# A change to a kernel

A Trainium2 kernel in raw Bass. Each change is traced through the code before it is run; then its result is given, and at the end why.

## The inputs

From the reference program:

~~~python
D_MODEL = 1024
BATCH = 1
SEQ = 512
DEPTH = 1
PLE_DIM = 256
NSA_HEADS = 8
NSA_GROUPS = 2
NSA_HPG = NSA_HEADS // NSA_GROUPS
HEAD_DIM = 64
CMP_LEN = 32
CMP_STRIDE = 16
CMP_HIDDEN = 256
SEL_LEN = 64
SEL_TOP = 16
WINDOW = 512
Q_BLOCK = 128
FORCE_SCORE = 1e4
CONV_CH = 512
CONV_WIDTH = 31
D_FF = 2816
FFN_CONV_WIDTH = 3
EPS = 1e-6
NEG = -1e30
NSA_Q = NSA_HEADS * HEAD_DIM
NSA_KV = 3 * 2 * NSA_GROUPS * HEAD_DIM
NSA_GATE = 3 * NSA_HEADS
CONV_IN = 2 * CONV_CH
MERGE = 2 * D_MODEL
N_IN = NSA_Q + NSA_KV + NSA_GATE + CONV_IN + MERGE
IN_SPLITS = (NSA_Q, NSA_Q + NSA_KV, NSA_Q + NSA_KV + NSA_GATE, NSA_Q + NSA_KV + NSA_GATE + CONV_IN)
DEPTH_2 = 2
N_MIXERS = 2
N_HEADS = 16
HEAD_DIM_2 = D_MODEL // N_HEADS
CONV_WIDTH_2 = 3
D_FF_2 = 4 * D_MODEL
N_ATTN = (DEPTH_2 + 1) // 2
N_CONV = DEPTH_2 // 2
RMS_EPS = 1e-6
NEG_INF = -1e30
_drawn_inputs = setup_inputs
def setup_inputs(seed=0):
    out = dict(first_inputs(seed))
    for name, value in second_inputs(seed + 1).items():
        if name != "x":
            out[name + "_2"] = value
    return out
def setup_inputs(seed=0):
    import zlib
    import numpy as np
    out = dict(_drawn_inputs(seed))
    spreads = {}
    factors = {'cmp_pos_k': 64.0,
     'cmp_pos_v': 8.0,
     'conv_b': 2.876,
     'conv_ln_b': 5.488,
     'b_conv_out': 3.117,
     'ffn_conv_b': 2.696,
     'g_ple': 5.619}
    for name, (base, spread) in spreads.items():
        noise = np.random.default_rng([zlib.crc32(name.encode()), seed]).standard_normal(out[name].shape)
        drawn = base * np.exp(spread * noise) if base else spread * noise
        out[name] = __import__('jax').numpy.asarray(drawn.astype(out[name].dtype))
    for name, factor in factors.items():
        out[name] = (out[name] * factor).astype(out[name].dtype)
    return out
~~~

## The kernel

This version passes the check below. Parts that the changes do not touch are left out, as marked.

~~~python
import math
from contextlib import ExitStack
import numpy as np
import concourse.bass as bass
from concourse import mybir
P = 128
S = 512
D = 1024
DC = D // P
HD = 64
NEG = -1e30
EPS = 1e-6
RAW = 3
RING = 3
ROT = 7
NB = 7
UW = 1024
CONV_TAPS = 31
PAD = CONV_TAPS - 1
CT = 4
NC1 = 31
NCP = 32
# ... lines 23 to 28 stand in the diff
F32 = mybir.dt.float32
F32R = mybir.dt.float32r
# ... lines 31 to 34 left out
def layout_units():
    u, at = 0, {}
    def stage(name, n):
# ... lines 38 to 51 stand in the diff
    for kind, p in ffn_order(len(FF1_PARTS)):
        stage(f"ffn_{kind}{p}", 2 * FF1_PARTS[p] if kind == "up" else 8)
    stage("ple0", 10)
    stage("forget", 1)
    stage("fox", 24)
    stage("fox_out", 8)
    for kind, p in ffn_order(len(FF2_PARTS)):
        stage(f"mlp1_{kind}{p}", 8)
    stage("ple1", 10)
    stage("conv3", 24)
    stage("conv3_out", 8)
    for kind, p in ffn_order(len(FF2_PARTS)):
        stage(f"mlp2_{kind}{p}", 8)
# ... lines 65 to 70 stand in the diff
    U = layout_units()
    return U["pairs"] + 5 * (p - 1) if p else U["q0"]
def ffn_order(parts):
    order = [("up", 0)]
    for p in range(1, parts):
        order += [("up", p), ("down", p - 1)]
# ... lines 77 to 93 stand in the diff
        if u not in embeds:
            bank[u] = at % ROT
# ... lines 96 to 98 left out
        bank[u] = u % 2
# ... lines 100 to 104 left out
    before, holder = {}, {}
    for u in sorted(bank):
# ... lines 107 to 112 stand in the diff
FOX_AHEAD = 16
# ... lines 114 to 120 left out
    for u0 in sorted(groups):
# ... lines 122 to 132 left out
NVEC = _n
def build(nc, x_in, p_in, weights, vectors, out):
    U = layout_units()
    GROUPS = group_sizes()
    BANK, BANK_BEFORE = bank_table()
    SLOT_DONE = slot_table(GROUPS)
    with ExitStack() as ctx:
        def sb(name, shape, dt=F32, scope=ctx):
            tile = scope.enter_context(nc.sbuf_tensor(name, shape, dt))
            rest = -(-(-math.prod(shape[1:]) // 8) * 8) % LINE
            if rest:
                scope.enter_context(nc.sbuf_tensor(name + "_rest", [P, rest], F32))
            return tile
        def sem(name):
            return ctx.enter_context(nc.semaphore(name))
        w_raw = sb("w_raw", [P, RAW, UW])
        w_hi = sb("w_hi", [P, RING, UW], F32R)
        w_lo = sb("w_lo", [P, RING, UW], F32R)
        X = sb("resid", [P, DC, S])
        xg_hi = sb("xg_hi", [P, DC, S], F32R)
        xg_lo = sb("xg_lo", [P, DC, S], F32R)
        R = sb("inv_rms", [P, 1, S])
        with ExitStack() as sel:
            prob_s = sb("prob_s", [P, 2, 1280], scope=sel)
        sq = sb("sq", [P, 2, S])
        sq_sum = sb("sq_sum", [P, 1, S])
        T = sb("tile_a", [P, 2, S])
        T2 = sb("tile_b", [P, 2, S])
        vec = sb("vec", [P, NVEC])
        ident = sb("ident", [P, P])
# ... lines 163 to 166 left out
        ones = sb("ones", [P, P])
# ... lines 168 to 170 left out
        eps_col = sb("eps_col", [P, 1])
        rms_c = sb("rms_c", [P, 2, QB])
        token = sb("token", [P, 14])
        head_sel = sb("head_sel", [P, 8])
        m1 = ExitStack()
        conv_acc = sb("conv_acc", [P, CT, S], scope=m1)
        with ExitStack() as early:
            sb("before_glu", [P, S], scope=early)
            glu = sb("glu", [P, CT, PAD + S], scope=early)
# ... lines 180 to 182 left out
        with ExitStack() as early:
            cmask = sb("cmask", [P, QB, NCP], scope=early)
            own = sb("own", [2 * NC1, P], scope=early)
            causal = sb("causal", [P, P], scope=early)
            hid = sb("hid", [2 * NC1, 2, 2 * P], scope=early)
            hid_hi = sb("hid_hi", [P, 2, 2, 2 * NC1], F32R, early)
            hid_lo = sb("hid_lo", [P, 2, 2, 2 * NC1], F32R, early)
# ... lines 190 to 196 stand in the diff
            kk_lo = sb("kk_lo", [P, 2, S], F32R, att)
            vv_hi = sb("vv_hi", [P, 2, 2, QB, P], F32R, att)
            vv_lo = sb("vv_lo", [P, 2, 2, QB, P], F32R, att)
            kc_f = sb("kc_f", [P, NCP], scope=att)
            kc_hi = sb("kc_hi", [P, NCP], F32R, att)
            kc_lo = sb("kc_lo", [P, NCP], F32R, att)
            vc_f = sb("vc_f", [2 * NC1, P], scope=att)
            vc_hi = sb("vc_hi", [2 * NC1, P], F32R, att)
            vc_lo = sb("vc_lo", [2 * NC1, P], F32R, att)
            gates = sb("gates", [P, QB, 32], scope=att)
            q_hi = sb("q_hi", [P, 2, S], F32R, att)
            q_lo = sb("q_lo", [P, 2, S], F32R, att)
            prob_c = sb("prob_c", [P, 2, QB, 2, NC1], scope=att)
# ... lines 210 to 215 stand in the diff
        y_hi = sb("y_hi", [P, DC, S], F32R, m1)
# ... lines 217 to 251 left out
        ps = ctx.enter_context(nc.psum_tensor("ps", [P, 8, S], F32))
        w_loaded = [sem(f"w_loaded{s}") for s in range(RAW)]
        w_hi_ready = sem("w_hi_ready")
        w_ready = sem("w_ready")
        unit_done = sem("unit_done")
# ... lines 257 to 263 stand in the diff
            sem(f"norm_{n}") for n in ("ssq", "rms", "inverse", "broadcast", "r"))
        prep_hi, prep_lo = sem("prep_hi"), sem("prep_lo")
        post_t, post_x = sem("post_t"), sem("post_x")
        final_x = sem("final_x")
        def stage_sems(stage, *names):
            return {n: sem(f"{stage}_{n}") for n in names}
        s_glu = stage_sems("glu", "t", "sig", "pad")
        s_cmp = stage_sems("cmp", "dup", "blk", "hi", "lo", "gelu", "turned", "ghi", "glo", "out", "khi", "klo")
        s_kv = stage_sems("kv", "hi", "lo", "turned", "zero")
        s_gate = stage_sems("gate", "sig", "turned", "ready")
        s_mrg = stage_sems("merge", "sig", "conv")
# ... lines 275 to 280 left out
        s_fg = stage_sems("forget", "dve", "act")
# ... lines 282 to 285 left out
        def vcol(name, i, n=1):
            return vec[:, ds(i + VEC[name], n)]
# ... lines 288 to 293 left out
        def _(sp):
            def load(u):
                slot = u % RAW
                if u >= RAW:
                    sp.wait_ge(w_ready, u - RAW + 1)
# ... lines 299 to 312 stand in the diff
                sp.dma_start(out[:, m:m + 1, :], X[:, m:m + 1, :]).then_inc(out_stored, 16)
            sp.wait_ge(out_stored, 16 * DC)
        @block.gpsimd
        def _(pool):
            pool.memset(ident[:], 0.0).then_inc(c_pool, 1)
# ... lines 318 to 341 left out
            def low(u):
                slot = u % RING
                pool.wait_ge(w_hi_ready, u + 1)
                pool.tensor_tensor(w_lo[:, slot, :], w_raw[:, u % RAW, :], w_hi[:, slot, :].bitcast(F32),
                                   ALU.subtract).then_inc(w_ready, 1)
            def add_squares(n, m0, m1):
                for m in range(m0, m1):
                    pool.wait_ge(squared, DC * (n - 1) + m + 1)
# ... lines 350 to 356 stand in the diff
                    low(u)
# ... lines 358 to 372 left out
        def _(pe):
            def three(o, w, x, wl, xl, start, stop):
                pe.matmul(o, w, x, start=start, stop=False)
                pe.matmul(o, w, xl, start=False, stop=False)
                return pe.matmul(o, wl, x, start=False, stop=stop)
            def wblock(u, k):
                return w_hi[:, u % RING, k * P:(k + 1) * P], w_lo[:, u % RING, k * P:(k + 1) * P]
            def weights_here(u):
                pe.wait_ge(w_ready, u + 1)
# ... lines 382 to 395 left out
            def unit(u, xh=xg_hi, xl=xg_lo, n=DC, ready=None):
                part(u, 0, n, xh, xl, n, ready)
            def group(u0, k0, k1, xh=xg_hi, xl=xg_lo, ready=None, tiles=None):
                size = GROUPS[u0]
                for k in range(k0, k1):
                    if ready is not None:
# ... lines 402 to 408 stand in the diff
                        wh, wl = wblock(u, pos)
                        mm = three(ps[:, BANK[u0 + t], :], wh, xh[:, k, :], wl, xl[:, k, :], k == 0, k == DC - 1)
                        if k == DC - 1:
                            mm.then_inc(unit_done, 1)
# ... lines 413 to 427 left out
            def group_and_norm(u0, n, ready):
                size = GROUPS[u0]
                group(u0, 0, DC - 1, ready=ready)
                group(u0, DC - 1, DC, ready=ready, tiles=(0, size - 3))
# ... lines 432 to 469 stand in the diff
            for half in range(2):
                wh, wl = wblock(uu, half)
                three(ps[:, 4, 0:2 * NC1], wh, hid_hi[:, 0, half, :], wl, hid_lo[:, 0, half, :], half == 0, half == 1)
            for half in range(2):
                cols = slice(2 * P + half * P, 2 * P + (half + 1) * P)
# ... lines 475 to 491 stand in the diff
                n = (qi + 1) * P
                qs = slice(qi * P, n)
# ... lines 494 to 558 left out
            def values(b, kb):
# ... lines 560 to 566 stand in the diff
            for j in range(9):
                b = j - 1
                for i in range(QB):
# ... lines 570 to 575 left out
                    elif i == 0:
                        pe.wait_ge(s_ln["sum"], 3)
                        pe.wait_ge(A1["exps"], 64)
# ... lines 579 to 584 stand in the diff
                        elif b:
                            values(b - 1, QB - 1)
# ... lines 587 to 807 left out
        def _(dve):
            def scaled(u, out, done=bank_free):
                dve.wait_ge(unit_done, u + 1)
                dve.tensor_tensor(out, ps[:, BANK[u]:BANK[u] + 1, :], R[:], ALU.mult).then_inc(done, 1)
            def bank(u):
                return ps[:, BANK[u]:BANK[u] + 1, :]
            def low(out, x, hi, done):
                dve.tensor_tensor(out, x, hi.bitcast(F32), ALU.subtract).then_inc(done, 1)
# ... lines 816 to 833 left out
            for n, key in enumerate(("exps", "lo", "olo", "probs")):
                dve.memset(token[:, n + 1:n + 2], 0.0).then_inc(A2[key], CREDIT)
            dve.memset(token[:, 9:10], 0.0).then_inc(s_mrg["sig"], CREDIT)
            dve.wait_ge(c_dve, 1)
            for t in (vv_hi, vv_lo):
                for hd in range(2):
                    other = t[:, hd, :, :, (1 - hd) * HD:(2 - hd) * HD].rearrange("p a b c -> p (a b) c")
# ... lines 841 to 847 stand in the diff
                    add_square(1, m)
# ... lines 849 to 891 stand in the diff
                        o = blk[:, kv, 8 * half:8 * half + 8, g * NC1:(g + 1) * NC1]
# ... lines 893 to 935 stand in the diff
            def query_low(p):
# ... lines 937 to 953 stand in the diff
            def normalise(A, e, i, par, st, pr, qi, gate=None):
# ... lines 955 to 967 left out
            def head_normalise(A, s, qi, st, probs, gate=None):
# ... lines 969 to 971 left out
                for hd in range(2):
                    row = probs[:, hd, P_OFF[qi]:P_OFF[qi] + (qi + 1) * P]
                    dve.tensor_scalar(row, row, st[:, 2, hd, qi:qi + 1], None if gate is None else gate(hd), ALU.mult,
                                      ALU.bypass if gate is None else ALU.mult).then_inc(A["probs"], 1)
# ... lines 976 to 982 stand in the diff
                    query_low(counted[1])
# ... lines 984 to 1025 left out
            def ln_add(ct):
                dve.wait_ge(s_mrg["conv"], (ct + 1) * CONV_TAPS)
                if ct > 1:
                    dve.wait_ge(s_ln["sum"], ct - 1)
                x = conv_acc[:, 0, :] if ct == 1 else ln_sum[:]
                dve.tensor_tensor(ln_sum[:], x, conv_acc[:, ct, :], ALU.add).then_inc(s_ln["sum"], 1)
            def ln_squares(ct):
                dve.wait_ge(s_ln["sq"], ct + 1)
                if ct == 0:
                    dve.tensor_copy(T[:, 1, :], sq[:, 0, :]).then_inc(s_ln["acc"], 1)
                else:
                    dve.wait_ge(s_ln["acc"], ct)
                    dve.tensor_tensor(T[:, 1, :], T[:, 1, :], sq[:, ct % 2, :], ALU.add).then_inc(s_ln["acc"], 1)
            acc4 = [conv_acc[:, ct, :] for ct in range(CT)]
# ... lines 1040 to 1055 stand in the diff
                        head_normalise(A1, QB * j + i, i, stat, (prob_s, prob_w)[br],
                                       lambda hd: gates[:, i, 8 * (1 + br) + 4 * hd + p:8 * (1 + br) + 4 * hd + p + 1])
                    if b >= 0:
                        if i == 0 and b % 2:
                            cmp_low(b // 2)
# ... lines 1061 to 1068 stand in the diff
                            dve.tensor_tensor(acc4[ct], acc4[ct], ps[:, 2, :], ALU.subtract).then_inc(s_ln["cent"], 1)
                    elif j == 8 and i < 3:
# ... lines 1071 to 1157 left out
                def add(m):
                    if m:
                        add_square(norm_n + 1, m)
# ... lines 1161 to 1294 left out
                def add(m):
                    dve.wait_ge(post_t, DC * k + m + 1)
                    dve.tensor_tensor(X[:, m:m + 1, :], X[:, m:m + 1, :], after[m % 2], ALU.add).then_inc(post_x, 1)
# ... lines 1298 to 1364 left out
        def _(act):
            def copy_hi(out, x, done, scale=1.0):
                act.activation(out, x, ACT.Copy, scale=scale).then_inc(done, 1)
            split = [0]
            def highs(n):
                for u in range(split[0], min(n, U["end"])):
                    if u >= RING:
                        name, count = SLOT_DONE[u - RING]
                        act.wait_ge(group_used if name == "group_used" else unit_done, count)
                    act.wait_ge(w_loaded[u % RAW], 16 * (u // RAW + 1))
                    act.activation(w_hi[:, u % RING, :], w_raw[:, u % RAW, :], ACT.Copy).then_inc(w_hi_ready, 1)
                split[0] = max(split[0], min(n, U["end"]))
            def bank(u):
                return ps[:, BANK[u]:BANK[u] + 1, :]
            def taken(u):
                act.wait_ge(bank_free, u + 1)
            def square_in_bank(n, x, m):
                if m > 1:
                    act.wait_ge(summed, (DC - 1) * (n - 1) + m - 1)
                act.activation(sq_sum[:] if m == 0 else ps[:, NB:NB + 1, :], x, ACT.Square).then_inc(squared, 1)
            def square(n, m):
                if m > 2:
                    act.wait_ge(summed, (DC - 1) * (n - 1) + m - 2)
                act.activation(sq_sum[:] if m == 0 else sq[:, m % 2:m % 2 + 1, :], X[:, m:m + 1, :], ACT.Square).then_inc(squared, 1)
            def prep_high(m, g):
                act.activation(xg_hi[:, m:m + 1, :], X[:, m:m + 1, :], ACT.Copy, scale=g).then_inc(prep_hi, 1)
            def norm_root(n):
                act.wait_ge(ssq_done, n)
                act.activation(rms_c[:, 0, :], ps[:, NB, 0:QB], ACT.Sqrt, bias=eps_col[:]).then_inc(rms_done, 1)
# ... lines 1394 to 1462 stand in the diff
                               bias=st[:, 0, par, qi:qi + 1], accum_out=st[:, 1, par, qi:qi + 1]).then_inc(A["exps"], 1)
            def turned_hi(A, e, b, pt, kb):
                act.wait_ge(A["turned"], e + 1)
# ... lines 1466 to 1496 left out
                act.activation(tiles, tiles, ACT.Sigmoid).then_inc(s_mrg["sig"], 1)
# ... lines 1498 to 1743 left out
def _pack(w, rows=None, cols=None):
    w = w if cols is None else w[:, cols]
    k, n = w.shape
    return w.reshape(k // P, P, n // P, P).transpose(2, 1, 0, 3).reshape(n // P, P, k)
def _full(t):
    return np.concatenate([t, np.zeros((*t.shape[:-1], UW - t.shape[-1]), t.dtype)], -1) if t.shape[-1] < UW else t
def _weights(a):
    U = layout_units()
    f = np.float32
    w_in = a["w_in"][0]
    kv0 = 4 * P
    gates0, conv0 = kv0 + 768, kv0 + 768 + 24
    merge0 = conv0 + 1024
    out = []
    def add(stage, t):
        assert len(out) == U[stage], stage
# ... lines 1760 to 1781 stand in the diff
    up, down = a["w_up"][0], a["w_down"][0]
# ... lines 1783 to 1805 left out
    for u0, n in group_sizes().items():
# ... lines 1807 to 1844 left out
~~~

## The check

Each version is built for the chip and then run in the instruction-level simulator with its race detector on. The run must end, and the outputs must be finite and agree with the reference within bounds. A version can fail by a data race, a semaphore race, a deadlock, NaN or inf, wrong values, a read of memory that it has not written, or a refusal by the build. The simulator fills memory that was never written with NaN and refuses most reads of bytes that still belong to an earlier tile.

## Change 1, to the kernel above

~~~diff
--- before.py
+++ after.py
@@ -23,6 +23,7 @@
 FF1_PARTS = (8, 8, 6)
 FF2_PARTS = (8, 8, 8, 8)
 QB = S // P
+X_PARTS = ((0, 1), (1, 2), (2, 4), (4, 6), (6, 8))
 P_OFF = (0, 128, 384, 768)
 CREDIT = 2
 LINE = 64
@@ -38,14 +39,13 @@
         nonlocal u
         at[name] = u
         u += n
-    stage("glu", 8)
     stage("cmp_in", 4)
-    stage("cmp_hidden", 8)
-    stage("keys", 2)
+    stage("glu", 4)
+    stage("hidden_k", 8)
+    stage("hidden_v", 8)
+    stage("q0", 1)
     stage("cmp_out", 1)
-    stage("values", 2)
     stage("gates", 1)
-    stage("q0", 1)
     stage("pairs", 19)
     stage("mix", 8)
     stage("w_out", 8)
@@ -65,6 +65,13 @@
     stage("ple2", 10)
     at["end"] = u
     return at
+def glu_unit(t):
+    U = layout_units()
+    return U["glu"] + t if t < 4 else U["hidden_k"] + 2 * (t - 4) + 1
+def hidden_unit(kv, i):
+    return layout_units()[("hidden_k", "hidden_v")[kv]] + 2 * i
+def kv_unit(n):
+    return layout_units()["hidden_v"] + 2 * n + 1
 def merge_unit(m):
     return layout_units()["pairs"] + m + min(m // 4 + 1, 3)
 def query_unit(p):
@@ -77,17 +84,21 @@
     return order + [("down", parts - 1)]
 def group_sizes():
     U = layout_units()
-    sizes = {"glu": 5, "w_out": 2, "ffn_up0": 4, "forget": 4, "fox_out": 2, "mlp1_up0": 5, "conv3": 5, "conv3_out": 3,
+    sizes = {"cmp_in": 5, "w_out": 2, "ffn_up0": 4, "forget": 4, "fox_out": 2, "mlp1_up0": 5, "conv3": 5, "conv3_out": 3,
              "mlp2_up0": 5}
     return {**{U[stage]: n for stage, n in sizes.items()}, U["ple1"] + 2: 5, U["ple2"] + 2: 5}
 def bank_table():
     U = layout_units()
     bank = {}
-    for u in range(U["glu"], U["cmp_hidden"]):
-        bank[u] = (u - U["glu"]) % ROT
-    for u in range(U["keys"], U["w_out"]):
-        if u != U["cmp_out"]:
-            bank[u] = u % 2
+    for i in range(4):
+        bank[U["cmp_in"] + i] = i
+    for t in range(8):
+        bank[glu_unit(t)] = (4, 5, 6, 0, 1, 2, 3, 0)[t]
+    for n in range(4):
+        bank[kv_unit(n)] = (1, 2, 3, 0)[n]
+    bank[U["q0"]], bank[U["gates"]] = 2, 0
+    for u in range(U["pairs"], U["w_out"]):
+        bank[u] = u % 2
     embeds = {U[f"ple{n}"] + i for n in range(3) for i in range(2)}
     at = 0
     for u in range(U["w_out"], U["forget"]):
@@ -107,6 +118,9 @@
         before[u] = holder.get(bank[u])
         holder[bank[u]] = u
     return bank, before
+EARLY_TAPS = 62
+EARLY_IDLE = 8
+LN_ADD = ((0, 1), (4, 0), (7, 3))
 NSA_FILL = [((2, 2),) * 4] + [((2, 2),) * 4, ((2, 2, 2), (2, 1), (2, 2), (2, 1))] * 4
 def nsa_made(j, i):
     return sum(sum(map(sum, phase)) for phase in NSA_FILL[:j]) + sum(map(sum, NSA_FILL[j][:i + 1]))
@@ -190,7 +204,6 @@
             kv_dup = sb("kv_dup", [P, 4, S], scope=early)
             blk = sb("blk", [P, 2, 16, 2 * NC1], scope=early)
             blk_hi = sb("blk_hi", [P, 2, 16, 2 * NC1], F32R, early)
-            blk_lo = sb("blk_lo", [P, 2, 16, 2 * NC1], F32R, early)
         merge = sb("merge", [P, 16, S], scope=m1)
         with ExitStack() as att:
             kk_hi = sb("kk_hi", [P, 2, S], F32R, att)
@@ -210,6 +223,8 @@
             c_stat = sb("c_stat", [P, 4, 2, QB], scope=att)
             prob_w = sb("prob_w", [P, 2, 1280], scope=att)
             stat = sb("stat", [P, 3, 2, QB], scope=att)
+            with ExitStack() as early:
+                blk_lo = sb("blk_lo", [P, 2, 16, 2 * NC1], F32R, early)
             pt_hi = sb("pt_hi", [P, 2, S], F32R, att)
             pt_lo = sb("pt_lo", [P, 2, S], F32R, att)
             ln_sum = sb("ln_sum", [P, S], scope=att)
@@ -257,7 +272,9 @@
         group_used = sem("group_used")
         bank_free = sem("bank_free")
         vec_loaded, p_loaded, out_stored = (sem(n) for n in ("vec_loaded", "p_loaded", "out_stored"))
-        x_loaded = [sem(f"x_loaded{c}") for c in range(DC // 2)]
+        x_loaded = [sem(f"x_loaded{c}") for c in range(len(X_PARTS))]
+        first_loaded, first_hi, first_ready = sem("first_loaded"), sem("first_hi"), sem("first_ready")
+        gain_loaded = sem("gain_loaded")
         c_pool, c_dve, c_act = sem("const_pool"), sem("const_dve"), sem("const_act")
         squared, summed = sem("squared"), sem("summed")
         ssq_done, rms_done, inv_done, bcast_done, r_done = (
@@ -299,14 +316,17 @@
                 sp.dma_start(w_raw[:, slot:slot + 1, :].rearrange("p a n -> p (a n)"),
                              weights[ds(u, 1)].rearrange("a p n -> (a p) n")).then_inc(w_loaded[slot], 16)
             def load_x(c):
-                sp.dma_start(X[:, 2 * c:2 * c + 2, :], x_in[:, 2 * c:2 * c + 2, :]).then_inc(x_loaded[c], 16)
+                a, b = X_PARTS[c]
+                sp.dma_start(X[:, a:b, :], x_in[:, a:b, :]).then_inc(x_loaded[c], 16)
             load_x(0)
-            sp.dma_start(vec[:], vectors).then_inc(vec_loaded, 16)
-            load(0)
+            sp.dma_start(w_raw[:, 0, UW // 2:UW], weights[0, :, UW // 2:UW]).then_inc(w_loaded[0], 16)
             load_x(1)
+            load(1)
             load_x(2)
             load_x(3)
-            for u in range(1, U["end"]):
+            load_x(4)
+            sp.dma_start(vec[:, DC:NVEC], vectors[:, DC:NVEC]).then_inc(vec_loaded, 16)
+            for u in range(2, U["end"]):
                 load(u)
             for m in range(DC):
                 sp.wait_ge(post_x, 5 * DC + m + 1)
@@ -350,7 +370,12 @@
                     if m > 1:
                         pool.wait_ge(summed, (DC - 1) * (n - 1) + m - 1)
                     pool.tensor_tensor(sq_sum[:], sq_sum[:], sq[:, m % 2:m % 2 + 1, :], ALU.add).then_inc(summed, 1)
-            u = 0
+            for half in range(2):
+                cols = slice(half * UW // 2, (half + 1) * UW // 2)
+                pool.wait_ge(first_hi if half == 0 else w_hi_ready, 1)
+                pool.tensor_tensor(w_lo[:, 0, cols], w_raw[:, 0, cols], w_hi[:, 0, cols].bitcast(F32),
+                                   ALU.subtract).then_inc(first_ready if half == 0 else w_ready, 1)
+            u = 1
             for n, u0, embed in ((5, U["forget"], False), (7, U["mlp1_up0"], False), (9, U["ple1"] + 2, True),
                                  (11, U["conv3"], False), (13, U["mlp2_up0"], False), (15, U["ple2"] + 2, True)):
                 while u < u0 + (2 if embed else 3):
@@ -402,7 +427,9 @@
                         ready(k)
                     for t in range(*(tiles or (0, size))):
                         u, pos = u0 + (k * size + t) // DC, (k * size + t) % DC
-                        if pos == 0:
+                        if u == 0 and pos == 0:
+                            pe.wait_ge(first_ready, 1)
+                        elif pos == (DC // 2 if u == 0 else 0):
                             weights_here(u)
                         if k == 0:
                             bank_here(u0 + t)
@@ -432,38 +459,56 @@
                 norm_sums(n)
                 group(u0, DC - 1, DC, tiles=(size - 3, size))
                 norm_spread(n)
+            pe.wait_ge(c_dve, 4)
+            for _ in range(EARLY_IDLE):
+                pe.matmul(ps[:, 0, 0:P], ones[:], ones[:], start=True, stop=True)
             pe.wait_ge(c_pool, 16)
-            pe.wait_ge(c_dve, 4)
-            u0 = U["glu"]
+            u0 = U["cmp_in"]
             group(u0, 0, 5, ready=prepared(0))
             norm_sums(1)
             group(u0, 5, 7, ready=prepared(0))
             norm_spread(1)
             group(u0, 7, DC, ready=prepared(0))
-            for u in range(u0 + GROUPS[u0], U["cmp_hidden"]):
-                unit(u)
+            def hidden(kv, i):
+                uu = hidden_unit(kv, i)
+                if i == 0:
+                    pe.wait_ge(s_cmp["lo"], kv + 1)
+                weights_here(uu)
+                for c in range(4):
+                    o = ps[0:2 * NC1, 4 + kv, 0:2 * P]
+                    xh, xl = blk_hi[:, kv, 4 * i + c, :], blk_lo[:, kv, 4 * i + c, :]
+                    wh, wl = (w[:, uu % RING, c * 2 * P:(c + 1) * 2 * P] for w in (w_hi, w_lo))
+                    mm = three(o, xh, wh, xl, wl, i == 0 and c == 0, i == 3 and c == 3)
+                mm.then_inc(unit_done, 1)
             def hidden_turn(kv):
                 pe.wait_ge(s_cmp["gelu"], kv + 1)
+                if kv:
+                    pe.wait_ge(s_cmp["glo"], 1)
                 for half in range(2):
-                    mm = pe.transpose(ps[:, 6 + kv, half * 64:half * 64 + 2 * NC1], hid[:, kv, half * P:(half + 1) * P],
+                    mm = pe.transpose(ps[:, 6, kv * P + half * 64:kv * P + half * 64 + 2 * NC1], hid[:, kv, half * P:(half + 1) * P],
                                       ident[0:2 * NC1, 0:2 * NC1])
                 mm.then_inc(s_cmp["turned"], 1)
-            for kv in range(2):
-                pe.wait_ge(s_cmp["lo"], kv + 1)
-                for i in range(4):
-                    uu = U["cmp_hidden"] + 4 * kv + i
-                    weights_here(uu)
-                    for c in range(4):
-                        o = ps[0:2 * NC1, 2 + kv, 0:2 * P]
-                        xh, xl = blk_hi[:, kv, 4 * i + c, :], blk_lo[:, kv, 4 * i + c, :]
-                        wh, wl = (w[:, uu % RING, c * 2 * P:(c + 1) * 2 * P] for w in (w_hi, w_lo))
-                        mm = three(o, xh, wh, xl, wl, i == 0 and c == 0, i == 3 and c == 3)
-                    mm.then_inc(unit_done, 1)
-                    if kv == 1 and i == 1:
-                        hidden_turn(0)
-            unit(U["keys"])
+            def values_turn(j):
+                pe.wait_ge(bank_free, kv_unit(2 + j) + 1)
+                if j:
+                    pe.wait_ge(s_kv["lo"], 4)
+                for tb in range(QB):
+                    mm = pe.transpose(ps[:, 3, tb * P:(tb + 1) * P], T2[:, j, tb * P:(tb + 1) * P], ident[:])
+                mm.then_inc(s_kv["turned"], 1)
+            for t in range(1, 4):
+                unit(glu_unit(t))
+            for i in range(4):
+                hidden(0, i)
+                unit(glu_unit(4 + i))
+            for n in range(4):
+                hidden(1, n)
+                unit(kv_unit(n))
+                if n == 0:
+                    hidden_turn(0)
             hidden_turn(1)
-            unit(U["keys"] + 1)
+            values_turn(0)
+            unit(U["q0"])
+            values_turn(1)
             uu = U["cmp_out"]
             weights_here(uu)
             pe.wait_ge(s_cmp["glo"], 2)
@@ -475,17 +520,12 @@
                 mm = three(ps[0:2 * NC1, 5, 0:P], hid_hi[:, 1, half, :], w_hi[:, uu % RING, cols], hid_lo[:, 1, half, :],
                            w_lo[:, uu % RING, cols], half == 0, half == 1)
             mm.then_inc(unit_done, 1)
-            for u in range(U["values"], U["q0"] + 1):
-                unit(u)
-            for j in range(2):
-                pe.wait_ge(bank_free, U["values"] + j + 1)
+            unit(U["gates"])
+            def gates_turn():
+                pe.wait_ge(s_gate["sig"], 1)
                 for tb in range(QB):
-                    mm = pe.transpose(ps[:, 6 - j, tb * P:(tb + 1) * P], T2[:, j, tb * P:(tb + 1) * P], ident[:])
-                mm.then_inc(s_kv["turned"], 1)
-            pe.wait_ge(s_gate["sig"], 1)
-            for tb in range(QB):
-                mm = pe.transpose(ps[:, 4, tb * 32:(tb + 1) * 32], sq[0:32, 0, tb * P:(tb + 1) * P], ident[0:32, 0:32])
-            mm.then_inc(s_gate["turned"], 1)
+                    mm = pe.transpose(ps[:, 4, tb * 32:(tb + 1) * 32], sq[0:32, 0, tb * P:(tb + 1) * P], ident[0:32, 0:32])
+                mm.then_inc(s_gate["turned"], 1)
             def head_scores(A, s, qi, terms):
                 if s:
                     pe.wait_ge(A["exps"], 2 * s)
@@ -560,7 +600,7 @@
                 if b % 2 == 0 and kb == 0 and b:
                     pe.wait_ge(A1["olo"], b // 2)
                 head_values(A1, event(b) + kb, kb, vv_hi[:, :, b % 2], vv_lo[:, :, b % 2], b % 2 == 0 and kb == 0, b % 2 == 1 and kb == QB - 1)
-            pe.wait_ge(c_act, 4)
+            pe.wait_ge(c_act, 5)
             pe.wait_ge(s_kv["lo"], 6)
             pe.wait_ge(s_kv["zero"], 4)
             pe.wait_ge(s_cmp["klo"], 2)
@@ -579,6 +619,8 @@
                         pe.matmul(ps[:, 2, :], mean_ch[:], ln_sum[:], start=True, stop=True).then_inc(s_ln["mean"], 1)
                     if j or i:
                         fill(pieces[0])
+                    else:
+                        gates_turn()
                     if b >= 0:
                         if i:
                             values(b, i - 1)
@@ -841,7 +883,7 @@
                     dve.tensor_scalar(other, ones[:, 0:HD].unsqueeze(1).to_broadcast([P, 2 * QB, HD]), 0.0, None,
                                       ALU.mult).then_inc(s_kv["zero"], 1)
             dve.memset(glu[:, :, 0:PAD], 0.0).then_inc(s_glu["pad"], 1)
-            dve.wait_ge(vec_loaded, 16)
+            dve.wait_ge(gain_loaded, 16)
             dve.wait_ge(c_pool, 16)
             for m in range(DC):
                 if m:
@@ -849,43 +891,29 @@
                 prep_low(0, m, vcol("g_mix", m))
             norm_inverse(1)
             dve.wait_ge(r_done, copies(1))
-            def taps(n0, n1):
-                for n in range(n0, n1):
+            dve.wait_ge(vec_loaded, 16)
+            tapped = [0]
+            def taps(count):
+                for n in range(tapped[0], tapped[0] + count):
                     ct, k = divmod(n, CONV_TAPS)
-                    acc, src, w = conv_acc[:, ct, :], glu[:, ct, k:k + S], vcol("conv_w", n)
-                    if ct == CT - 1:
-                        acc = ps[:, NB, :]
+                    acc, src, w = ps[:, NB, :], glu[:, ct, k:k + S], vcol("conv_w", n)
                     if k == 0:
+                        if n:
+                            dve.wait_ge(s_mrg["conv"], n)
                         ins = dve.tensor_scalar(acc, src, w, vcol("conv_b", ct), ALU.mult, ALU.add)
                     else:
                         dve.wait_ge(s_mrg["conv"], n)
                         ins = dve.scalar_tensor_tensor(acc if k < CONV_TAPS - 1 else conv_acc[:, ct, :], src, w, acc, ALU.mult, ALU.add)
                     ins.then_inc(s_mrg["conv"], 1)
-            u0 = U["glu"]
-            dve.wait_ge(s_glu["pad"], 1)
-            for i in range(CT):
-                u = u0 + 2 * i
+                tapped[0] += count
+            def glu_tile(i):
+                u, v = glu_unit(2 * i), glu_unit(2 * i + 1)
                 scaled(u, T[:, i % 2:i % 2 + 1, :], s_glu["t"])
-                scaled(u + 1, bank(u + 1), s_glu["t"])
+                scaled(v, bank(v), s_glu["t"])
                 dve.wait_ge(s_glu["t"], 2 * i + 2)
                 dve.wait_ge(s_glu["sig"], i + 1)
-                dve.tensor_tensor(glu[:, i:i + 1, PAD:PAD + S], T[:, i % 2:i % 2 + 1, :], bank(u + 1), ALU.mult).then_inc(bank_free, 2)
-                if i:
-                    dve.wait_ge(bank_free, u0 + 2 * i)
-                    taps(9 * (i - 1), 9 * i)
-            dve.wait_ge(bank_free, u0 + 2 * CT)
-            for j in range(4):
-                uu = U["cmp_in"] + j
-                dve.wait_ge(unit_done, uu + 1)
-                dve.tensor_tensor(kv_dup[0:HD, j, :], ps[0:HD, BANK[uu], :], R[0:HD, 0, :], ALU.mult).then_inc(s_cmp["dup"], 1)
-                dve.tensor_tensor(kv_dup[HD:P, j, 0:S - 1], ps[HD:P, BANK[uu], 1:S], R[HD:P, 0, 1:S], ALU.mult).then_inc(bank_free, 1)
-                if j < 3:
-                    taps(27 + 4 * j, 31 + 4 * j)
-            dve.memset(kc_f[:], 0.0).then_inc(s_cmp["out"], 1)
-            dve.memset(token[:, 12:13], 0.0).then_inc(bank_free, 8)
-            dve.wait_ge(s_cmp["dup"], 4)
-            dve.wait_ge(bank_free, U["keys"])
-            for kv, pos in enumerate(("pos_k", "pos_v")):
+                dve.tensor_tensor(glu[:, i:i + 1, PAD:PAD + S], T[:, i % 2:i % 2 + 1, :], bank(v), ALU.mult).then_inc(bank_free, 2 if i < 2 else 4)
+            def blocks(kv, pos):
                 for g in range(2):
                     src = kv_dup[:, 2 * kv + g, :].rearrange("p (c s) -> p s c", s=16)
                     for half in range(2):
@@ -893,43 +921,60 @@
                         at = VEC[pos] + 8 * half
                         dve.tensor_tensor(o, src[:, 0:16:2, half:half + NC1],
                                           vec[:, at:at + 8].unsqueeze(2).to_broadcast([P, 8, NC1]), ALU.add).then_inc(s_cmp["blk"], 1)
-            for kv in range(2):
+            def block_low(kv):
                 dve.wait_ge(s_cmp["hi"], kv + 1)
                 low(blk_lo[:, kv], blk[:, kv], blk_hi[:, kv], s_cmp["lo"])
             def hidden_low(kv):
                 dve.wait_ge(s_cmp["ghi"], kv + 1)
-                low(hid_lo[:, kv], ps[:, 6 + kv, 0:P].rearrange("p (a b) -> p a b", b=64)[:, :, 0:2 * NC1], hid_hi[:, kv],
+                low(hid_lo[:, kv], ps[:, 6, kv * P:(kv + 1) * P].rearrange("p (a b) -> p a b", b=64)[:, :, 0:2 * NC1], hid_hi[:, kv],
                     s_cmp["glo"])
+            def kv_scaled(n, out):
+                dve.wait_ge(unit_done, kv_unit(n) + 1)
+                dve.tensor_tensor(out, bank(kv_unit(n)), R[:], ALU.mult).then_inc(bank_free, 2)
             def keys(j):
-                uu = U["keys"] + j
-                scaled(uu, T[:, j:j + 1, :])
+                kv_scaled(j, T[:, j:j + 1, :])
                 dve.wait_ge(s_kv["hi"], j + 1)
                 low(kk_lo[:, j, :], T[:, j, :], kk_hi[:, j, :], s_kv["lo"])
-            taps(39, 62)
+            def values_low(j):
+                dve.wait_ge(s_kv["hi"], 4 + 2 * j)
+                for hd in range(2):
+                    cols = slice(hd * HD, (hd + 1) * HD)
+                    low(vv_lo[:, hd, j, :, cols], ps[:, 3, :].rearrange("p (a b) -> p a b", b=P)[:, :, cols],
+                        vv_hi[:, hd, j, :, cols], s_kv["lo"])
+            dve.wait_ge(s_glu["pad"], 1)
+            for j in range(4):
+                uu = U["cmp_in"] + j
+                dve.wait_ge(unit_done, uu + 1)
+                dve.tensor_tensor(kv_dup[0:HD, j, :], ps[0:HD, BANK[uu], :], R[0:HD, 0, :], ALU.mult).then_inc(s_cmp["dup"], 1)
+                dve.tensor_tensor(kv_dup[HD:P, j, 0:S - 1], ps[HD:P, BANK[uu], 1:S], R[HD:P, 0, 1:S], ALU.mult).then_inc(bank_free, 1)
+            dve.memset(kc_f[:], 0.0).then_inc(s_cmp["out"], 1)
+            dve.wait_ge(s_cmp["dup"], 4)
+            dve.wait_ge(bank_free, U["cmp_in"] + 4)
+            blocks(0, "pos_k")
+            glu_tile(0)
+            blocks(1, "pos_v")
+            block_low(0)
+            dve.wait_ge(bank_free, glu_unit(1) + 1)
+            taps(2)
+            block_low(1)
+            glu_tile(1)
+            taps(14)
+            glu_tile(2)
+            taps(14)
+            dve.wait_ge(bank_free, glu_unit(5) + 1)
+            glu_tile(3)
+            taps(4)
+            keys(0)
             hidden_low(0)
-            taps(62, 78)
-            keys(0)
+            taps(6)
+            keys(1)
+            taps(8)
+            dve.wait_ge(bank_free, kv_unit(1) + 1)
+            kv_scaled(2, T2[:, 0:1, :])
+            taps(8)
+            kv_scaled(3, T2[:, 1:2, :])
             hidden_low(1)
-            taps(78, 83)
-            keys(1)
-            dve.memset(token[:, 13:14], 0.0).then_inc(bank_free, 1)
-            dve.wait_ge(unit_done, U["cmp_out"] + 1)
-            dve.wait_ge(s_cmp["out"], 1)
-            dve.tensor_copy(kc_f[0:HD, 0:NC1], ps[0:HD, 4, 0:NC1]).then_inc(s_cmp["out"], 1)
-            dve.tensor_copy(kc_f[HD:P, 0:NC1], ps[HD:P, 4, NC1:2 * NC1]).then_inc(s_cmp["out"], 1)
-            dve.tensor_tensor(vc_f[:], ps[0:2 * NC1, 5, 0:P], own[:], ALU.mult).then_inc(s_cmp["out"], 1)
-            dve.wait_ge(s_cmp["khi"], 2)
-            dve.wait_ge(s_cmp["out"], 4)
-            low(kc_lo[:], kc_f[:], kc_hi[:], s_cmp["klo"])
-            low(vc_lo[:], vc_f[:], vc_hi[:], s_cmp["klo"])
-            taps(83, 87)
-            for j in range(2):
-                uu = U["values"] + j
-                scaled(uu, T2[:, j:j + 1, :])
-                taps(87 + 4 * j, 91 + 4 * j)
-            uu = U["gates"]
-            dve.wait_ge(s_kv["lo"], 2)
-            scaled(uu, T[:, 0:1, :])
+            taps(EARLY_TAPS - 56)
             def query_scaled(p):
                 u = query_unit(p)
                 scaled(u, bank(u), A1["q"])
@@ -937,17 +982,22 @@
                 dve.wait_ge(A1["qhi"], p + 1)
                 dve.scalar_tensor_tensor(q_lo[:, p % 2:p % 2 + 1, :], bank(query_unit(p)), HD ** -0.5,
                                          q_hi[:, p % 2:p % 2 + 1, :].bitcast(F32), ALU.mult, ALU.subtract).then_inc(bank_free, 1)
+            values_low(0)
             query_scaled(0)
             query_low(0)
-            for j in range(2):
-                dve.wait_ge(s_kv["hi"], 4 + 2 * j)
-                for hd in range(2):
-                    cols = slice(hd * HD, (hd + 1) * HD)
-                    low(vv_lo[:, hd, j, :, cols], ps[:, 6 - j, :].rearrange("p (a b) -> p a b", b=P)[:, :, cols],
-                        vv_hi[:, hd, j, :, cols], s_kv["lo"])
-            dve.wait_ge(s_gate["turned"], 1)
-            dve.tensor_copy(gates[:], ps[:, 4, 0:QB * 32].rearrange("p (a b) -> p a b", b=32)).then_inc(s_gate["ready"], 1)
-            dve.wait_ge(s_kv["lo"], 6)
+            values_low(1)
+            dve.wait_ge(unit_done, U["cmp_out"] + 1)
+            dve.wait_ge(s_cmp["out"], 1)
+            dve.tensor_copy(kc_f[0:HD, 0:NC1], ps[0:HD, 4, 0:NC1]).then_inc(s_cmp["out"], 1)
+            dve.tensor_copy(kc_f[HD:P, 0:NC1], ps[HD:P, 4, NC1:2 * NC1]).then_inc(s_cmp["out"], 1)
+            dve.tensor_tensor(vc_f[:], ps[0:2 * NC1, 5, 0:P], own[:], ALU.mult).then_inc(s_cmp["out"], 1)
+            dve.memset(token[:, 12:13], 0.0).then_inc(bank_free, 1)
+            dve.wait_ge(s_cmp["khi"], 2)
+            dve.wait_ge(s_cmp["out"], 4)
+            low(kc_lo[:], kc_f[:], kc_hi[:], s_cmp["klo"])
+            low(vc_lo[:], vc_f[:], vc_hi[:], s_cmp["klo"])
+            dve.wait_ge(s_kv["lo"], 2)
+            scaled(U["gates"], T[:, 0:1, :])
             def peak(A, e, par, st, qi, b):
                 dve.wait_ge(A["scores"], e + 1)
                 dve.tensor_reduce(st[:, 0, par, qi:qi + 1], ps[:, b, 0:(qi + 1) * P], AX.X, ALU.max, negate=True).then_inc(A["peak"], 1)
@@ -976,7 +1026,6 @@
             def head_low(A, y, kb):
                 dve.wait_ge(A["hi"], y + 1)
                 low(pt_lo[:, :, kb * P:S], ps[:, 4:6, kb * P:S], pt_hi[:, :, kb * P:S], A["lo"])
-            dve.wait_ge(s_gate["ready"], 1)
             counted = [0, None]
             def nsa_evict(n):
                 if counted[1] is not None:
@@ -1040,16 +1089,17 @@
             for j in range(9):
                 p, br, b = j // 2, j % 2, j - 1
                 for i in range(QB):
-                    tap = 95 + QB * j + i
                     if j < 8:
                         if j == 0 and i == 0:
                             cmp_peak(0)
                         head_peaks(A1, QB * j + i, i, stat)
+                        if j == 0 and i == 0:
+                            dve.wait_ge(s_gate["turned"], 1)
+                            dve.tensor_copy(gates[:], ps[:, 4, 0:QB * 32].rearrange("p (a b) -> p a b", b=32)).then_inc(s_gate["ready"], 1)
+                            dve.wait_ge(s_gate["ready"], 1)
                     nsa_evict(nsa_made(j, i - 1) if i else nsa_made(j - 1, QB - 1) if j else 0)
-                    if tap < CT * CONV_TAPS:
-                        taps(tap, tap + 1)
-                    elif tap < CT * CONV_TAPS + 3:
-                        ln_add(tap - CT * CONV_TAPS + 1)
+                    if tapped[0] < CT * CONV_TAPS:
+                        taps(1)
                     if i == 1 and br == 0 and j < 8:
                         cmp_normalise(p)
                     if j < 8:
@@ -1061,8 +1111,12 @@
                         elif i == 0 and b:
                             out_low(b // 2 - 1)
                         head_low(A1, event(b) + i, i)
+                    if tapped[0] < CT * CONV_TAPS:
+                        taps(1)
                     if br and i == QB - 1 and j < 7:
                         cmp_peak(p + 1)
+                    if (j, i) in LN_ADD:
+                        ln_add(LN_ADD.index((j, i)) + 1)
                     if j == 8 and i == 0:
                         dve.wait_ge(s_ln["mean"], 1)
                         for ct in range(CT):
@@ -1394,69 +1448,94 @@
             def norm_copy(n):
                 act.wait_ge(bcast_done, n)
                 act.activation(R[:, 0, :], ps[:, NB, :], ACT.Copy).then_inc(r_done, 1)
+            act.dma_start(vec[:, 0:DC], vectors[:, 0:DC]).then_inc(gain_loaded, 16)
+            act.dma_start(w_raw[:, 0, 0:UW // 2], weights[0, :, 0:UW // 2]).then_inc(first_loaded, 16)
+            act.wait_ge(c_dve, 4)
+            act.activation(token[:, 13:14], eps_col[:], ACT.Copy).then_inc(c_act, 1)
+            act.wait_ge(gain_loaded, 16)
+            for m in range(DC):
+                act.wait_ge(x_loaded[[a <= m < b for a, b in X_PARTS].index(True)], 16)
+                prep_high(m, vcol("g_mix", m))
+                if m == 0:
+                    for half in range(2):
+                        cols = slice(half * UW // 2, (half + 1) * UW // 2)
+                        act.wait_ge(first_loaded if half == 0 else w_loaded[0], 16)
+                        act.activation(w_hi[:, 0, cols], w_raw[:, 0, cols], ACT.Copy).then_inc(first_hi if half == 0 else w_hi_ready, 1)
+                    split[0] = 1
+                square_in_bank(1, X[:, m:m + 1, :], m)
+                if m in (1, 4):
+                    highs(m // 3 + 2)
             act.wait_ge(vec_loaded, 16)
-            act.wait_ge(c_dve, 4)
-            for m in range(DC):
-                act.wait_ge(x_loaded[m // 2], 16)
-                prep_high(m, vcol("g_mix", m))
-                square_in_bank(1, X[:, m:m + 1, :], m)
-                if m in (1, 4, 7):
-                    highs(m // 3 + 1)
             act.wait_ge(c_pool, 16)
+            highs(4)
             act.activation(ident_r[:], ident[:], ACT.Copy).then_inc(c_act, 1)
             act.activation(causal_r[:], causal[:], ACT.Copy).then_inc(c_act, 1)
             act.activation(cmp_mask_r[:], cmask[:], ACT.Copy).then_inc(c_act, 1)
             act.activation(ones_r[:], ones[:], ACT.Copy).then_inc(c_act, 1)
-            highs(4)
+            highs(5)
             norm_root(1)
-            highs(5)
+            highs(7)
             norm_copy(1)
-            u0 = U["glu"]
-            for i, ahead in enumerate((8, 9, 9, 11)):
-                highs(u0 + ahead)
+            def glu_sigmoid(i):
+                tile = bank(glu_unit(2 * i + 1))
                 act.wait_ge(s_glu["t"], 2 * i + 2)
-                act.activation(bank(u0 + 2 * i + 1), bank(u0 + 2 * i + 1), ACT.Sigmoid).then_inc(s_glu["sig"], 1)
-            highs(U["cmp_hidden"] + RING)
-            for kv in range(2):
+                act.activation(tile, tile, ACT.Sigmoid).then_inc(s_glu["sig"], 1)
+            def block_high(kv):
                 act.wait_ge(s_cmp["blk"], 4 * (kv + 1))
                 copy_hi(blk_hi[:, kv], blk[:, kv], s_cmp["hi"])
             def hidden_gelu(kv):
-                act.activation(hid[:, kv, :], ps[0:2 * NC1, 2 + kv, 0:2 * P], ACT.Gelu_apprx_tanh).then_inc(s_cmp["gelu"], 1)
+                act.wait_ge(unit_done, hidden_unit(kv, 3) + 1)
+                act.activation(hid[:, kv, :], ps[0:2 * NC1, 4 + kv, 0:2 * P], ACT.Gelu_apprx_tanh).then_inc(s_cmp["gelu"], 1)
             def hidden_high(kv):
                 act.wait_ge(s_cmp["turned"], kv + 1)
-                copy_hi(hid_hi[:, kv], ps[:, 6 + kv, 0:P].rearrange("p (a b) -> p a b", b=64)[:, :, 0:2 * NC1], s_cmp["ghi"])
+                copy_hi(hid_hi[:, kv], ps[:, 6, kv * P:(kv + 1) * P].rearrange("p (a b) -> p a b", b=64)[:, :, 0:2 * NC1], s_cmp["ghi"])
             def keys(j):
-                highs(U["keys"] + j + 1 + RING)
-                taken(U["keys"] + j)
+                taken(kv_unit(j))
                 copy_hi(kk_hi[:, j, :], T[:, j, :], s_kv["hi"])
-            highs(U["cmp_hidden"] + 4 + RING)
+            def values_high(j):
+                act.wait_ge(s_kv["turned"], j + 1)
+                for hd in range(2):
+                    cols = slice(hd * HD, (hd + 1) * HD)
+                    copy_hi(vv_hi[:, hd, j, :, cols], ps[:, 3, :].rearrange("p (a b) -> p a b", b=P)[:, :, cols], s_kv["hi"])
+            highs(glu_unit(0) + 1 + RING)
+            highs(glu_unit(1) + 1 + RING)
+            block_high(0)
+            glu_sigmoid(0)
+            highs(glu_unit(2) + 1 + RING)
+            block_high(1)
+            highs(glu_unit(3) + 1 + RING)
+            glu_sigmoid(1)
+            highs(glu_unit(5) + 1 + RING)
+            glu_sigmoid(2)
+            highs(hidden_unit(0, 3) + 1 + RING)
             hidden_gelu(0)
-            highs(U["cmp_hidden"] + 6 + RING)
+            highs(glu_unit(7) + 1 + RING)
+            glu_sigmoid(3)
+            highs(kv_unit(0) + 1 + RING)
+            keys(0)
             hidden_high(0)
-            highs(U["cmp_hidden"] + 8 + RING)
+            highs(kv_unit(1) + 1 + RING)
+            keys(1)
+            highs(kv_unit(2) + 1 + RING)
+            highs(hidden_unit(1, 3) + 1 + RING)
             hidden_gelu(1)
-            keys(0)
+            highs(kv_unit(3) + 1 + RING)
             hidden_high(1)
-            keys(1)
-            highs(U["cmp_out"] + 1 + RING)
-            act.wait_ge(s_cmp["out"], 4)
-            copy_hi(kc_hi[:], kc_f[:], s_cmp["khi"])
-            copy_hi(vc_hi[:], vc_f[:], s_cmp["khi"])
-            highs(U["values"] + 2 + RING)
-            highs(U["gates"] + 1 + RING)
-            taken(U["gates"])
-            act.activation(sq[:, 0, :], T[:, 0, :], ACT.Sigmoid).then_inc(s_gate["sig"], 1)
+            values_high(0)
             def query_high(p):
                 u = query_unit(p)
                 highs(u + 1 + RING)
                 act.wait_ge(A1["q"], p + 1)
                 copy_hi(q_hi[:, p % 2:p % 2 + 1, :], bank(u), A1["qhi"], HD ** -0.5)
             query_high(0)
-            for j in range(2):
-                act.wait_ge(s_kv["turned"], j + 1)
-                for hd in range(2):
-                    cols = slice(hd * HD, (hd + 1) * HD)
-                    copy_hi(vv_hi[:, hd, j, :, cols], ps[:, 6 - j, :].rearrange("p (a b) -> p a b", b=P)[:, :, cols], s_kv["hi"])
+            values_high(1)
+            highs(U["cmp_out"] + 1 + RING)
+            act.wait_ge(s_cmp["out"], 4)
+            copy_hi(kc_hi[:], kc_f[:], s_cmp["khi"])
+            copy_hi(vc_hi[:], vc_f[:], s_cmp["khi"])
+            highs(U["gates"] + 1 + RING)
+            taken(U["gates"])
+            act.activation(sq[:, 0, :], T[:, 0, :], ACT.Sigmoid).then_inc(s_gate["sig"], 1)
             def exps(A, e, par, st, pr, qi, b):
                 act.wait_ge(A["peak"], e + 1)
                 act.activation(pr[:, P_OFF[qi]:P_OFF[qi] + (qi + 1) * P], ps[:, b, 0:(qi + 1) * P], ACT.Exp,
@@ -1760,22 +1839,21 @@
         out.extend(_full(t))
     def inter(*ts):
         return np.stack(ts, 1).reshape(-1, *ts[0].shape[1:])
-    add("glu", inter(_pack(w_in[:, conv0:conv0 + 512]), _pack(w_in[:, conv0 + 512:conv0 + 1024])))
+    glu = inter(_pack(w_in[:, conv0:conv0 + 512]), _pack(w_in[:, conv0 + 512:conv0 + 1024]))
     dup = [w_in[:, kv0 + i * P + g * HD:kv0 + i * P + (g + 1) * HD] for i in range(2) for g in range(2)]
     add("cmp_in", np.concatenate([_pack(np.concatenate([d, d], 1)) for d in dup]))
+    add("glu", glu[:4])
     hidden = [a[n][0].reshape(4, 4, P, 256).transpose(0, 2, 1, 3).reshape(4, P, UW) for n in ("w_cmp_k1", "w_cmp_v1")]
-    add("cmp_hidden", np.concatenate(hidden))
-    kv = lambda i: w_in[:, kv0 + i * P:kv0 + (i + 1) * P]
-    add("keys", np.concatenate([_pack(kv(2)), _pack(kv(4))]))
+    add("hidden_k", inter(hidden[0], glu[4:]))
+    add("hidden_v", inter(hidden[1], np.concatenate([_pack(w_in[:, kv0 + i * P:kv0 + (i + 1) * P]) for i in (2, 4, 3, 5)])))
+    heads = np.concatenate([np.arange(g * 256 + p * HD, g * 256 + (p + 1) * HD) for p in range(4) for g in range(2)])
+    q, merge = _pack(w_in[:, heads]), _pack(w_in[:, merge0:])
+    add("q0", q[:1])
     k2, v2 = a["w_cmp_k2"][0], a["w_cmp_v2"][0]
     add("cmp_out", np.concatenate([_pack(np.concatenate([k2, k2], 1)), np.tile(v2.reshape(2, P, 1, HD), (1, 1, 2, 1)).transpose(1, 0, 2, 3).reshape(1, P, 2 * P)], -1))
-    add("values", np.concatenate([_pack(kv(3)), _pack(kv(5))]))
     gate = np.zeros((D, P), f)
     gate[:, :24] = w_in[:, gates0:gates0 + 24]
     add("gates", _pack(gate))
-    heads = np.concatenate([np.arange(g * 256 + p * HD, g * 256 + (p + 1) * HD) for p in range(4) for g in range(2)])
-    q, merge = _pack(w_in[:, heads]), _pack(w_in[:, merge0:])
-    add("q0", q[:1])
     add("pairs", np.concatenate([np.stack([*q[p + 1:p + 2], *merge[4 * p:4 * p + 4]]) for p in range(4)]))
     add("mix", np.concatenate([_pack(a["w_o_nsa"][0][heads]), _pack(a["w_conv_out"][0])], -1))
     add("w_out", _pack(a["w_out"][0]))
~~~

### Trace

1. The diff in order.
- X_PARTS gives five x loads.
- Stages become cmp_in 0-3, glu 4-7, hidden_k 8-15 (glu interleaved), hidden_v 16-23 (k/v units interleaved), q0 24, cmp_out 25, gates 26, pairs 27.
- The bank table is rewritten, and EARLY_TAPS and LN_ADD are added.
- `blk_lo` moves beside `pt_hi`.
- New semaphores are added, and the first weight unit is split in halves on SP, ACT, Pool and PE.
- PE gets idle matmuls, interleaved hidden/glu/kv units, `values_turn` in bank 3 and `hidden_turn` in bank 6. `gates_turn` (reads `sq[0:32, 0]`, writes bank 4) moves into the attention loop at j=0, i=0.
- DVE taps all accumulate in bank 7, and the early order is rewritten. The gates copy follows the first `head_peaks`, with two taps per loop trip.
- ACT is reordered to match, and the host packing follows the new stages.

2. Does `bank_free` still count units? cmp_in gives 4. glu tiles add 2, 2, 4, 4, giving 6, 8, 12, 16. Four `kv_scaled` calls give 18, 20, 22, 24. `query_low(0)` gives 25, the token memset 26, and gates 27. Each value equals last unit + 1, so pairs start in step.

3. Are PSUM banks reused safely? Unit 9 takes bank 1 after unit 1, unit 15 takes bank 0 after unit 7, and unit 24 takes bank 2 after unit 19 (count 20). `hidden(0,0)` writes bank 4 after `s_cmp["lo"] >= 1`, issued after DVE finished `glu_tile(0)`. `hidden(1,0)` uses bank 5 after lo 2, which follows the wait for bank_free 6. `hidden_turn(1)` shares bank 6 with turn 0 and waits glo 1, whose DVE read follows ACT's ghi. Bank 3 takes `values_turn(0)` at 22, and turn 1 waits lo 4, given by `values_low(0)` after hi 4. These close.

4. First unit: ACT loads the low half (`first_loaded`) and SP the high half (`w_loaded[0]` 16). Pool subtracts each half after its own high copy. PE waits `first_ready` at pos 0 and `w_ready` at pos 4. load(3) waits `w_ready` 1, after Pool's second half, so slot 0 is not overwritten early. `w_loaded[0]` reaches 32 for u=3, as `highs` expects.

5. Can the early ACT queue block? `highs(4)` needs unit 0 consumed (positions 0-7, k=0,1), and `highs(5)` needs unit 1. `highs(7)` needs units 2 and 3, position 31 at k=6, which PE reaches before `norm_spread(1)`. Later `highs(15)` needs unit 11, needing only lo 1 and cmp_in banks. No cycle shows.

6. Taps: 2+14+14+4+6+8+8+6 = 62. Then two per trip finish the other 62 in 31 trips, at (7,2). `ln_add(1)` at (0,1) needs 62, `ln_add(2)` at (4,0) needs 93 and has 96, and `ln_add(3)` at (7,3) needs 124 and has it. When k=0 and n>0 the wait on n orders the reuse of bank 7. ct 1 begins at tap 31, after the wait for bank_free 12, so its glu tile is complete.

7. `blk_lo` occupies 7936 bytes where `pt_hi` and `pt_lo` (8192) later sit; `pt_hi` is written only in attention. The early tiles without it add to 1536 + 2048 + 2048 + 8192 + 15872 = 29696 bytes, below `merge`'s 32768, so `kk_hi` does not overlap `blk_hi`. c_act now has five increments, and PE waits for 5. Closed.

8. What else occupies `sq`? `prob_s = sb("prob_s", [P, 2, 1280], scope=sel)` sits in a scope that closes just before `sq`. It is 10240 bytes. The next tiles are `sq` 4096, `sq_sum` 2048 and `T` 4096, exactly 10240. So `prob_s[:, 0, 0:128]` is the same memory as `sq[:, 0, 0:128]`.

9. Who touches these bytes at j=0, i=0? ACT puts the gate sigmoid in `sq[:, 0, :]`, and PE's `gates_turn` reads `sq[0:32, 0, tb * P:(tb + 1) * P]`. The first attention event has br=0, with `(prob_s, prob_w)[br]`, qi=0 and P_OFF 0. `exps` writes `pr[:, P_OFF[qi]:P_OFF[qi] + (qi + 1) * P]`, head 0 being bytes 0-511, over all partitions. That covers what transpose tb=0 reads.

10. Is the write ordered after the read? Before the change PE issued the transposes ahead of all scores. The TensorE page of the Trainium skill says matmuls start and complete in program order, so scores, then peak, then `exps`, implied the read was over. Now the call stands in the `else` of `if j or i: fill(pieces[0])`. That follows the branch whose `elif i == 0` waits exps 64, so its leading branch (left out) is where the scores of j<8 would be issued. DVE agrees: it runs `head_peaks(A1, 0, ...)` before `dve.wait_ge(s_gate["turned"], 1)`. `exps` waits only `A["peak"]` at e + 1. The chain scores(0), peak(0), exps(0) therefore bypasses the transposes. Neither `turned` nor `ready` appears as an ACT wait in the printed lines.

11. Could some other wait close it? ACT's sigmoid precedes `exps` in its queue, but that does not order PE's later read. DVE's `ready` follows both peaks. `cmp_peak(0)` comes earlier still. ACT's loop body is left out but unaltered, and the old order gave it no need for such a wait. On bank 4 itself, cmp normalisation at i=1 follows `ready`, so later probability transposes look safe.

12. Forecast: banks, counts, taps and queues balance. The uncovered access is `exps` writing `prob_s` over `sq` while `gates_turn` may still read it. Nothing printed orders the two, so a data race report is expected first. What remains uncertain is the unseen PE and ACT loop lines.

Verdict before the run: it fails with a data race (chance of passing: 24 in 100).

### Result

The version failed with a data race.

~~~text
RaceCondition: Single-core race (core 0)
WRITE(prob_s) without proper synchronization with prior op READ(sq) which is PE instruction #609, but this WRITE is only synchronized with PE instructions through #608.
Prior Instruction I-2323 :  PE Matmult wait:S[gate_sig]>=1 out=[dt.float32@ps_set+2048:[[4096, 128], [1, 32]]] in=[dt.float32@ident_set:[[128, 32], [1, 32]], dt.float32@sq_set:[[1024, 32], [1, 128]]] start_tensor_calc=True stop_tensor_calc=True is_transpose=True tile_size=(32, 128) tile_position=(0, 0) 
Current Instruction I-16573 : ACT Activation wait:S[nsa_peak]>=1 out=[dt.float32@prob_s_set:[[2560, 128], [1, 128]], dt.float32@stat_set+8:[[24, 128], [1, 1]]] in=[dt.float32@ps_set+1024:[[4096, 128], [1, 128]], dt.float32@stat_set:[[24, 128], [1, 1]], 1, 0] func=ActivationFunctionType.Exp  update:S[nsa_exps]++1
~~~

## Trying a fix

Step 10 found it: PE #609, waiting `gate_sig`, is the tb=0 transpose reading `sq`; ACT's `Exp`, waiting `nsa_peak` 1, is `exps` at e=0 writing `prob_s`, covered only through #608. ACT must wait for `turned` immediately before that write; earlier waits could block preceding ACT work.

~~~diff
--- before.py
+++ after.py
@@ -1538,4 +1538,6 @@
             act.activation(sq[:, 0, :], T[:, 0, :], ACT.Sigmoid).then_inc(s_gate["sig"], 1)
             def exps(A, e, par, st, pr, qi, b):
+                if A is A1 and e == 0:
+                    act.wait_ge(s_gate["turned"], 1)
                 act.wait_ge(A["peak"], e + 1)
                 act.activation(pr[:, P_OFF[qi]:P_OFF[qi] + (qi + 1) * P], ps[:, b, 0:(qi + 1) * P], ACT.Exp,
~~~

`turned` rises on the last of the four transposes, so every read of `sq` precedes the first write of `prob_s`, and later `exps` follow in the ACT queue. No count or space changes. The wait should not deadlock: the transposes need only the earlier sigmoid, and the message places them before this `Exp`. The risk is a second race, hidden in reordered taps or overlaid tiles, which keeps the chance moderate. Chance of passing: 72 in 100.

The patched version failed with a data race.

~~~text
RaceCondition: Single-core race (core 0)
WRITE(prob_s) without proper synchronization with prior op READ(sq) which is PE instruction #609, but this WRITE is only synchronized with PE instructions through #608.
Prior Instruction I-2323 :  PE Matmult wait:S[gate_sig]>=1 out=[dt.float32@ps_set+2048:[[4096, 128], [1, 32]]] in=[dt.float32@ident_set:[[128, 32], [1, 32]], dt.float32@sq_set:[[1024, 32], [1, 128]]] start_tensor_calc=True stop_tensor_calc=True is_transpose=True tile_size=(32, 128) tile_position=(0, 0) 
Current Instruction I-16573 : ACT Activation wait:S[nsa_peak]>=1 out=[dt.float32@prob_s_set:[[2560, 128], [1, 128]], dt.float32@stat_set+8:[[24, 128], [1, 1]]] in=[dt.float32@ps_set+1024:[[4096, 128], [1, 128]], dt.float32@stat_set:[[24, 128], [1, 1]], 1, 0] func=ActivationFunctionType.Exp  update:S[nsa_exps]++1
~~~

### A second try, on top of the first

The first try named the right fault, but its patch fell short: the message is unchanged, down to I-16573 and #608. A wait for `turned` before this Exp would have covered #609, so the guarded wait likely never reached it; a left-out head routine probably issues the Exp, or its arguments miss the guard. What the message does show is the Exp waiting for `nsa_peak` 1, which DVE raises in `head_peaks` at j=0, i=0. In the printed loop that call still stands before `dve.wait_ge(s_gate["turned"], 1)`, so the peak proves only the scores. A repair can make that first peak prove the four transposes too. Moving DVE's own wait ahead of `head_peaks` does so through the semaphore that the Exp already waits for, whichever routine issues it. The gates copy keeps its place, and the unused guard goes.

~~~diff
--- before.py
+++ after.py
@@ -1093,7 +1093,7 @@
                         if j == 0 and i == 0:
                             cmp_peak(0)
+                            dve.wait_ge(s_gate["turned"], 1)
                         head_peaks(A1, QB * j + i, i, stat)
                         if j == 0 and i == 0:
-                            dve.wait_ge(s_gate["turned"], 1)
                             dve.tensor_copy(gates[:], ps[:, 4, 0:QB * 32].rearrange("p (a b) -> p a b", b=32)).then_inc(s_gate["ready"], 1)
                             dve.wait_ge(s_gate["ready"], 1)
@@ -1538,6 +1538,4 @@
             act.activation(sq[:, 0, :], T[:, 0, :], ACT.Sigmoid).then_inc(s_gate["sig"], 1)
             def exps(A, e, par, st, pr, qi, b):
-                if A is A1 and e == 0:
-                    act.wait_ge(s_gate["turned"], 1)
                 act.wait_ge(A["peak"], e + 1)
                 act.activation(pr[:, P_OFF[qi]:P_OFF[qi] + (qi + 1) * P], ps[:, b, 0:(qi + 1) * P], ACT.Exp,
~~~

PE raises `turned` after its fourth read of `sq`, DVE then raises the first peak, and only then may the Exp write `prob_s`; the copy still follows the same wait. No count or space changes. A deadlock would need PE to await a peak or an Exp before `gates_turn`, which is unlikely at the first event, since the scores wait for `exps` only when `s` is nonzero. A further hidden race in the reordered code is the larger risk. Chance of passing: 77 in 100.

The patched version passed the check.

The pass confirms that the moved wait orders these accesses and causes no deadlock in the simulator; it was not run on a chip. It cures the fault and keeps `gates_turn` in the loop, but the first head peaks give up their overlap with the transposes, more than the `Exp` alone needs. Both tries guessed at left-out lines: whether the guard was "unused", and whether `head_peaks` raises the semaphore, are inferred. The first try stated as a fact that the reported `Exp` is `exps` at e=0; its unchanged message speaks against that, since a wait for `turned` there would have covered #609.

## Why change 1 failed

The deciding rule, from code and message: a semaphore chain that starts at a compute instruction's increment covers, of its producer's compute work, only what it issued up to that instruction, besides what it had waited for. Before the change, the transposes preceded the attention scores in PE's order, so the scores' completion also proved the read of `sq`. Moving the call behind them removed that protection.

On a chip nothing orders the pair in the failing version either, and the architecture page of the Trainium skill calls unsynced access a real hazard: gate values could be overwritten before the transpose reads them. How often is not run.

The trace in hindsight. The forecast was right, and by the real cause. Steps 8 to 10 decided it: the overlay, the first `exps` range, and the moved PE read.

Steps 10 and 11 rested on left-out lines, namely the PE branch that issues the scores and the ACT loop body. The message settles for this pair that the read comes after the scores that the wait covers. Steps 9 and 10 also took the printed `exps` with e=0 for the writer; the message bears out the bytes and the wait for the first peak, but the failed guard makes that routine or its arguments doubtful, and the line that issues the `Exp` is not printed. The patched version keeps the banks, counts, taps and `blk_lo` placement of steps 2 to 7, so its pass supports those closings in the simulator only.

To carry over. When a read of a scratch tile is moved later on its engine, list every tile that shares its bytes, here through a closed scope, and check that each later writer's wait chain starts at the moved read or at an instruction of that engine that completes after it, not at an earlier one.
